# A change to a kernel

A Trainium2 kernel in Tile. Each change is traced through the code before it is run; then its result is given, and at the end why.

## The inputs

From the reference program:

~~~python
D_MODEL = 2048
BATCH = 1
SEQ = 512
DEPTH = 1
ML_HEADS = 8
ML_QK_DIM = D_MODEL // 2 // ML_HEADS
ML_V_DIM = D_MODEL // ML_HEADS
ML_QK_WIDTH = ML_HEADS * ML_QK_DIM
ML_WIDTH = ML_HEADS * ML_V_DIM
GATE_SOFTCAP = 15.0
DN_HEADS = 16
DN_HEAD_DIM = D_MODEL // DN_HEADS
DN_WIDTH = DN_HEADS * DN_HEAD_DIM
CONV_WIDTH = 4
CHUNK = 64
NORM_EPS = 1e-6
IN_SIZES = (ML_QK_WIDTH, ML_QK_WIDTH, ML_WIDTH, ML_WIDTH, ML_WIDTH, ML_HEADS, ML_HEADS,
            3 * DN_WIDTH, DN_WIDTH, DN_HEADS, DN_HEADS,
            D_MODEL, D_MODEL)
IN_DIM = sum(IN_SIZES)
OUT_DIM = ML_WIDTH + DN_WIDTH
kernel_name = "hybrid_mlstm_gdn_gated_merge"
_drawn_inputs = setup_inputs
def setup_inputs(seed: int = 0) -> dict:
    key = jax.random.key(seed)
    ks = jax.random.split(key, 13)
    x = jax.random.normal(ks[0], (BATCH, SEQ, D_MODEL), jnp.float32)
    norm_w = 1.0 + 0.05 * jax.random.normal(ks[1], (DEPTH, D_MODEL), jnp.float32)
    w_in = jax.random.normal(ks[2], (DEPTH, D_MODEL, IN_DIM), jnp.float32) * D_MODEL ** -0.5
    ml_i_bias = 0.1 * jax.random.normal(ks[3], (DEPTH, ML_HEADS), jnp.float32)
    ml_f_bias = 3.0 + 0.5 * jax.random.normal(ks[4], (DEPTH, ML_HEADS), jnp.float32)
    ml_norm_w = 1.0 + 0.05 * jax.random.normal(ks[5], (DEPTH, ML_WIDTH), jnp.float32)
    dn_conv_w = jax.random.normal(ks[6], (DEPTH, CONV_WIDTH, 3 * DN_WIDTH), jnp.float32) * CONV_WIDTH ** -0.5
    dn_a_log = jnp.log(jax.random.uniform(ks[7], (DEPTH, DN_HEADS), jnp.float32, 1.0, 16.0))
    dt = jnp.exp(jax.random.uniform(ks[8], (DEPTH, DN_HEADS), jnp.float32,
                                    math.log(1e-3), math.log(1e-1)))
    dn_dt_bias = dt + jnp.log(-jnp.expm1(-dt))
    dn_norm_w = 1.0 + 0.05 * jax.random.normal(ks[9], (DEPTH, DN_HEAD_DIM), jnp.float32)
    w_out = jax.random.normal(ks[10], (DEPTH, OUT_DIM, D_MODEL), jnp.float32) * OUT_DIM ** -0.5
    final_norm_w = 1.0 + 0.05 * jax.random.normal(ks[11], (D_MODEL,), jnp.float32)
    return {"x": x, "norm_w": norm_w, "w_in": w_in, "ml_i_bias": ml_i_bias,
            "ml_f_bias": ml_f_bias, "ml_norm_w": ml_norm_w, "dn_conv_w": dn_conv_w,
            "dn_a_log": dn_a_log, "dn_dt_bias": dn_dt_bias, "dn_norm_w": dn_norm_w,
            "w_out": w_out, "final_norm_w": final_norm_w}
def setup_inputs(seed=0):
    import zlib
    import numpy as np
    out = dict(_drawn_inputs(seed))
    spreads = {}
    factors = {'ml_i_bias': 64.0, 'ml_norm_w': 8.0, 'dn_norm_w': 4.613}
    for name, (base, spread) in spreads.items():
        noise = np.random.default_rng([zlib.crc32(name.encode()), seed]).standard_normal(out[name].shape)
        drawn = base * np.exp(spread * noise) if base else spread * noise
        out[name] = __import__('jax').numpy.asarray(drawn.astype(out[name].dtype))
    for name, factor in factors.items():
        out[name] = (out[name] * factor).astype(out[name].dtype)
    return out
~~~

## The kernel

This version passes the check below. Parts that the changes do not touch are left out, as marked.

~~~python
from contextlib import ExitStack
import concourse.bass as bass
import concourse.tile as tile
from concourse import mybir
from concourse.masks import make_identity
from concourse._compat import with_exitstack
F32 = mybir.dt.float32
F32R = mybir.dt.float32r
AF = mybir.ActivationFunctionType
ALU = mybir.AluOpType
PSUM = bass.MemoryType.PSUM
DRAM = bass.MemoryType.DRAM
P = 128
S = 512
NC = S // P
D = 2048
KT = D // P
NB = 256
KP = 2
NO = 512
NRAW, NSPL = 4, 4
RAHEAD, SAHEAD = 4, 3
PRIO = 1500
# ... lines 24 to 30 stand in the diff
ML_Q, ML_K, ML_V, ML_O, ML_Z = 0, 1024, 2048, 4096, 6144
ML_I = 8192
DN_Q, DN_K, DN_V, DN_Z = 8208, 10256, 12304, 14352
DN_B = 16400
# ... lines 35 to 40 stand in the diff
def hybrid_block(
    ctx: ExitStack,
    tc: tile.TileContext,
    x: bass.AP,
    norm_w: bass.AP,
    w_in: bass.AP,
    ml_i_bias: bass.AP,
# ... lines 48 to 51 left out
    dn_dt_bias: bass.AP,
    dn_norm_w: bass.AP,
    w_out: bass.AP,
    final_norm_w: bass.AP,
    out: bass.AP,
):
    nc = tc.nc
# ... lines 59 to 69 stand in the diff
    G.memset(ones2, 1.0)
    convc = cp.tile([P, 192], F32, tag="convc", name="convc")
    normc = cp.tile([P, 33], F32, tag="normc", name="normc")
    bia = cp.tile([P, 96], F32, tag="bia", name="bia")
    def load_params(tp, psp):
        nr = tp.tile([33, P], F32, tag="prow", name="nrow")
        nc.sync.dma_start(nr[0:16, :], norm_w.rearrange("(a p) -> a p", p=P))
# ... lines 77 to 80 left out
        for i in range(2):
            cr = tp.tile([96, P], F32, tag="crow", name=f"crow{i}", bufs=2)
            nc.sync.dma_start(cr, cv[i * 96:(i + 1) * 96, :])
            crs.append(cr)
        o = 0
        for ap, n in ((ml_i_bias, MLH), (ml_f_bias, MLH), (dn_a_log, DNH), (dn_dt_bias, DNH)):
            nc.sync.dma_start(bia[:, o:o + n], ap.partition_broadcast(P))
            o += n
        pt = psp.tile([P, 512], F32, tag="wk", name="pprm")
        T.transpose(pt[:, 0:33], nr, ident[0:33, 0:33])
        for i in range(2):
            T.transpose(pt[:, 64 + 96 * i:160 + 96 * i], crs[i], ident[0:96, 0:96])
        V.tensor_copy(normc[:, 0:16], pt[:, 0:16])
        V.tensor_scalar(out=normc[:, 16:32], in0=pt[:, 16:32], scalar1=0.25, scalar2=None, op0=ALU.mult)
        V.tensor_scalar(out=normc[:, 32:33], in0=pt[:, 32:33], scalar1=0.5, scalar2=None, op0=ALU.mult)
        V.tensor_scalar(out=convc, in0=pt[:, 64:256], scalar1=0.5, scalar2=None, op0=ALU.mult)
    def split_hi(hi, src):
# ... lines 98 to 136 stand in the diff
    def next_w(kind, c, k):
# ... lines 138 to 146 stand in the diff
        return tc.high_priority(offset=level * PRIO)
    clock = {"t": 0}
    active = []
    def start(gen, wait=0):
        active.append([gen, clock["t"] + wait])
    def tick():
        clock["t"] += 1
        for r in list(active):
            if r[1] <= clock["t"]:
                try:
                    r[1] = clock["t"] + (next(r[0]) or 2)
                except StopIteration:
# ... lines 159 to 201 stand in the diff
        return ps
    def proj_wide(col0, ps):
# ... lines 204 to 215 stand in the diff
    xts = []
    for c in range(NC):
        xt = p0.tile([P, D], F32, tag=f"x{c}", name=f"xt{c}")
        for i in range(2):
            nc.sync.dma_start(xt[:, i * HD:(i + 1) * HD], x[c * P:(c + 1) * P, i * HD:(i + 1) * HD])
        xts.append(xt)
    load_params(p0, psw)
    for _ in range(2):
        load_raw()
    wg = p0.tile([P, KT, 48], F32, tag="wg", name="wg")
    wgp = p0.tile([P, KT, 112], F32R, tag="wgp", name="wgp")
    wgh, wgl = wgp[:, :, 0:48], wgp[:, :, 64:112]
    G.memset(wgp[:, :, 48:64].bitcast(F32), 0.0)
    nc.sync.dma_start(wg[:, :, 0:16], w_in[:, ML_I:ML_I + 16].rearrange("(k p) n -> p k n", p=P))
    nc.sync.dma_start(wg[:, :, 16:48], w_in[:, DN_B:DN_B + 32].rearrange("(k p) n -> p k n", p=P))
    ss = p0.tile([P, NC, 2], F32, tag="ss", name="ss")
    rs = p0.tile([P, NC], F32, tag="rs", name="rs")
    mhalf = cp.tile([P, NC], F32, tag="mhalf", name="mhalf")
    G.memset(mhalf, -0.5)
    half = cp.tile([P, 2, NC], F32, tag="half", name="half")
    G.memset(half, 0.5)
    for c in range(NC):
        xt = xts[c]
        jk = p0.tile([P, HD], F32, tag="jk", name="jk", bufs=2)
        A.activation(jk, xt[:, 0:HD], AF.Square, accum_out=ss[:, c, 0:1])
        jv = p0.tile([P, HD], F32, tag="jv", name="jv", bufs=2)
        V.scalar_tensor_tensor(out=jv, in0=xt[:, HD:D], scalar=1.0, in1=xt[:, HD:D], op0=ALU.mult, op1=ALU.mult,
                               accum_out=ss[:, c, 1:2])
        V.tensor_tensor(out=rs[:, c:c + 1], in0=ss[:, c, 0:1], in1=ss[:, c, 1:2], op=ALU.add)
        V.tensor_scalar(out=rs[:, c:c + 1], in0=rs[:, c:c + 1], scalar1=1.0 / D, scalar2=EPS,
                        op0=ALU.mult, op1=ALU.add)
        G.tensor_tensor(out=rs[:, c:c + 1], in0=rs[:, c:c + 1], in1=mhalf[:, c:c + 1], op=ALU.pow)
# ... lines 248 to 281 stand in the diff
    emcol = cp.tile([P, NC, MLH], F32, tag="emcol", name="emcol")
    ngam = cp.tile([P, NC, DNH], F32, tag="ngam", name="ngam")
# ... lines 284 to 289 stand in the diff
        sml = wk.tile([P, 10, NC, 24], F32, tag="big", name="sml", bufs=2)
        gt = wk.tile([P, NC, 48], F32, tag="big", name="gt", bufs=2)
        V.tensor_copy(gt, pgt[:, :, 0:48])
        V.tensor_tensor(out=gt, in0=gt, in1=pgt[:, :, 64:112], op=ALU.add)
        tb = sml[:, 0, :, 0:16]
        A.activation(tb, gt[:, :, 16:32], AF.Tanh, scale=0.5)
        V.tensor_scalar(out=beta, in0=tb, scalar1=0.5, scalar2=0.5, op0=ALU.mult, op1=ALU.add)
        cf = sml[:, 1, :, 0:16]
        V.tensor_tensor(out=cf, in0=gt[:, :, 0:16], in1=bia[:, 0:16].unsqueeze(1).to_broadcast([P, NC, 16]), op=ALU.add)
        A.activation(cf, cf, AF.Tanh, scale=1.0 / CAP)
        y, e, z, z2, sr, sp = (sml[:, i] for i in range(2, 8))
        V.tensor_scalar(out=y[:, :, 0:8], in0=cf[:, :, 8:16], scalar1=-CAP, scalar2=None, op0=ALU.mult)
        V.tensor_tensor(out=y[:, :, 8:24], in0=gt[:, :, 32:48], in1=bia[:, 32:48].unsqueeze(1).to_broadcast([P, NC, 16]), op=ALU.add)
        V.tensor_scalar(out=cf[:, :, 0:8], in0=cf[:, :, 0:8], scalar1=CAP, scalar2=None, op0=ALU.mult)
        V.scalar_tensor_tensor(out=e, in0=y, scalar=-1.0, in1=y, op0=ALU.mult, op1=ALU.max)
        A.activation(e, e, AF.Exp, scale=-1.0)
        V.tensor_scalar(out=z, in0=e, scalar1=2.0, scalar2=None, op0=ALU.add)
        V.reciprocal(z, z)
        V.tensor_tensor(out=z, in0=z, in1=e, op=ALU.mult)
        V.tensor_tensor(out=z2, in0=z, in1=z, op=ALU.mult)
        V.tensor_scalar(out=sr, in0=z2, scalar1=2.0 / 17.0, scalar2=2.0 / 15.0, op0=ALU.mult, op1=ALU.add)
        for n in (13, 11, 9, 7, 5, 3, 1):
            V.tensor_tensor(out=sr, in0=sr, in1=z2, op=ALU.mult)
            V.tensor_scalar(out=sr, in0=sr, scalar1=2.0 / n, scalar2=None, op0=ALU.add)
        V.tensor_tensor(out=sr, in0=sr, in1=z, op=ALU.mult)
        V.scalar_tensor_tensor(out=sp, in0=y, scalar=0.0, in1=sr, op0=ALU.max, op1=ALU.add)
        V.tensor_scalar(out=sp[:, :, 0:8], in0=sp[:, :, 0:8], scalar1=-1.0, scalar2=None, op0=ALU.mult)
        ea = sml[:, 8, 0, 0:16]
        A.activation(ea, bia[:, 16:32], AF.Exp)
        V.scalar_tensor_tensor(out=sp[:, :, 8:24], in0=sp[:, :, 8:24], scalar=-1.0,
                               in1=ea.unsqueeze(1).to_broadcast([P, NC, 16]), op0=ALU.mult, op1=ALU.mult)
        yield 10
        pri = psw.tile([P, S], F32, tag="wk", name="pri")
        prf = psw.tile([P, S], F32, tag="wk", name="prf")
        prg = pso.tile([P, S], F32, tag="o", name="prg")
        for c in range(NC):
            tsl = slice(c * P, (c + 1) * P)
            T.transpose(pri[0:MLH, tsl], cf[:, c, 0:8], ident)
            T.transpose(prf[0:MLH, tsl], sp[:, c, 0:8], ident)
            T.transpose(prg[0:DNH, tsl], sp[:, c, 8:24], ident)
        def row(n, name, tag="g"):
            return wk.tile([n, S], F32, tag=tag, name=name, bufs=2 if tag == "dm" else 4)
# ... lines 332 to 339 left out
        V.tensor_tensor_scan(out=gam, data0=msk, data1=gr, initial=0.0, op0=ALU.mult, op1=ALU.add)
        nc.scalar.dma_start(rows_d[16:32, :], gam)
        V.tensor_tensor_scan(out=br, data0=msk[0:MLH, :], data1=fr, initial=0.0, op0=ALU.mult, op1=ALU.add)
        V.tensor_tensor_scan(out=mr, data0=fr, data1=ir, initial=0.0, op0=ALU.add, op1=ALU.max)
        nr, iw, ar, er = row(MLH, "nr", "ke"), row(MLH, "iw", "vn"), row(MLH, "ar", "vn"), row(MLH, "er", "vn")
        V.tensor_tensor(out=nr, in0=br, in1=mr, op=ALU.subtract)
        V.tensor_tensor(out=ar, in0=ir, in1=br, op=ALU.subtract)
        A.activation(er, mr, AF.Exp, scale=-1.0)
# ... lines 348 to 353 left out
        pc = psw.tile([P, NC, 32], F32, tag="wk", name="pc")
        for c in range(NC):
            tsl = slice(c * P, (c + 1) * P)
            T.transpose(pc[:, c, 16:32], gam[:, tsl], ident[0:DNH, 0:DNH])
            T.transpose(pc[:, c, 0:8], ar[:, tsl], ident[0:MLH, 0:MLH])
            T.transpose(pc[:, c, 8:16], er[:, tsl], ident[0:MLH, 0:MLH])
        A.activation(negeg, pc[:, :, 16:32], AF.Exp)
        V.tensor_scalar(out=ngam, in0=pc[:, :, 16:32], scalar1=-1.0, scalar2=None, op0=ALU.mult)
        V.tensor_scalar(out=negeg, in0=negeg, scalar1=-1.0, scalar2=None, op0=ALU.mult)
# ... lines 363 to 366 left out
    for i in range(NYP):
        t = wk.tile([P, S + 3], F32, tag=f"yp{i}", name=f"yp{i}", bufs=1)
        G.memset(t[:, 0:3], 0.0)
        yps.append(t)
    for i in range(NTB):
        t = wk.tile([P, NC, P], F32, tag=f"tb{i}", name=f"tb{i}", bufs=1)
        G.memset(t, 0.0)
        tbs.append(t)
        t = wk.tile([64, NC, 64], F32, tag=f"ta{i}", name=f"ta{i}", bufs=1)
        G.memset(t, 0.0)
        tas.append(t)
    cnt = {"yp": 0, "tb": 0}
    def row_bcast(r, name):
        t = wk.tile([P, NC, P], F32, tag="rb", name=name, bufs=3)
        nc.sync.dma_start(t.rearrange("p c t -> p (c t)"), rows_d[r, :].partition_broadcast(P))
        return t
    def bc(col, n):
        return col.unsqueeze(2).to_broadcast([P, NC, n])
    def conv_silu(ps, ct, dst):
        yp = yps[cnt["yp"] % NYP]
        cnt["yp"] += 1
        with urgent():
            A.copy(yp[:, 3:S + 3], ps)
        V.tensor_scalar(out=dst, in0=yp[:, 3:S + 3], scalar1=convc[:, 144 + ct:145 + ct], scalar2=None, op0=ALU.mult)
        for j in (2, 1, 0):
            V.scalar_tensor_tensor(out=dst, in0=yp[:, j:j + S], scalar=convc[:, 48 * j + ct:48 * j + ct + 1], in1=dst,
                                   op0=ALU.mult, op1=ALU.add)
# ... lines 394 to 406 stand in the diff
            with urgent():
                A.activation(jk, pk[:, c, :], AF.Square, accum_out=dst[:, c:c + 1])
    def dn_front_k(hs, kq, u):
        for j in range(2):
            h = hs[j]
            rb = row_bcast(16 + h, "gb")
            dm = wk.tile([P, NC, P], F32, tag="dm", name="dm")
            G.affine_select(out=dm, in_=rb, pattern=[[0, NC], [1, P]], channel_multiplier=-1, base=0,
                            compare_op=ALU.is_ge, fill=-1e30)
            A.activation(rb, rb, AF.Exp)
            ge = wk.tile([P, NC], F32, tag="ge", name="ge", bufs=4)
            V.tensor_copy(ge, rb[:, :, P - 1])
            for c in range(NC):
                A.activation(dm[:, c, :], dm[:, c, :], AF.Exp, bias=ngam[:, c, h:h + 1])
            u["dm"].append((dm, rb, ge))
        nk = wk.tile([P, 2, NC], F32, tag="nk", name="nk")
        cs = wk.tile([P, 2, NC], F32, tag="cs", name="cs")
        for j in range(2):
            pk = psw.tile([P, NC, P], F32, tag="wk", name="pkt")
            for c in range(NC):
                T.transpose(pk[:, c, :], kq[j][:, 0, c * P:(c + 1) * P], ident)
            token_norms(pk, nk[:, j, :])
            ke = wk.tile([P, NC, P], F32, tag="ke", name="ke", bufs=4)
            with urgent():
                A.copy(ke, pk)
            u["ke"].append(ke)
            yield 1
        V.tensor_scalar(out=nk, in0=nk, scalar1=EPS, scalar2=None, op0=ALU.add)
        V.reciprocal(cs, nk)
        for j in range(2):
            V.tensor_tensor(out=cs[:, j, :], in0=cs[:, j, :], in1=beta[:, :, hs[j]], op=ALU.mult)
        u["nk"] = nk
        for j in range(2):
            dm, eg, ge = u["dm"][j]
            G.tensor_tensor(out=dm, in0=dm, in1=bc(cs[:, j, :], P), op=ALU.mult)
            ke = u["ke"][j]
            G.tensor_tensor(out=ke, in0=ke, in1=bc(dm[:, :, P - 1], P), op=ALU.mult)
        G.tensor_tensor(out=nk, in0=nk, in1=half, op=ALU.pow)
        yield 3
        ld = dr.tile([2 * NC, 4, BS, BS], F32, tag="ld", name="ld", bufs=2)
        for j in range(2):
            aq = wk.tile([P, NC, 2, P], F32, tag="aq", name="aq", bufs=4)
            u["aq"].append(aq)
            pk = psw.tile([P, NC, P], F32, tag="wk", name="pk")
            for c in range(NC):
                tsl = slice(c * P, (c + 1) * P)
                T.matmul(pk[:, c, :], kq[j][:, 0, tsl], kq[j][:, 0, tsl], start=True, stop=True)
            with urgent():
                V.tensor_tensor(out=aq[:, :, 0, :], in0=pk, in1=u["dm"][j][0], op=ALU.mult)
# ... lines 456 to 485 left out
    def dn_front_q(hs, kq, u):
        qe = wk.tile([P, 2, NC], F32, tag="qe", name="qe")
        for j in range(2):
            pk = psw.tile([P, NC, P], F32, tag="wk", name="pqt")
# ... lines 490 to 493 left out
        V.tensor_scalar(out=qe, in0=qe, scalar1=EPS, scalar2=EPS * P, op0=ALU.add, op1=ALU.mult)
        u["qe"] = qe
        for j in range(2):
            pk = psw.tile([P, NC, P], F32, tag="wk", name="pqk")
            for c in range(NC):
                tsl = slice(c * P, (c + 1) * P)
# ... lines 500 to 507 left out
    def dn_back(j, hs, kq, u):
        h = hs[j]
        aq, qt, ke, ge = u["aq"][j], u["qt"][j], u["ke"][j], u["dm"][j][2]
        nk, qe = u["nk"], u["qe"]
        pv = psw.tile([P, NC, P], F32, tag="wk", name="pvt")
# ... lines 513 to 528 left out
        p1 = psw.tile([P, NC, BS], F32, tag="wk", name="p1")
# ... lines 530 to 539 left out
        p2 = psw.tile([P, 2, NC, BS], F32, tag="wk", name="p2")
# ... lines 541 to 552 left out
        p3 = psw.tile([P, NC, 64], F32, tag="wk", name="p3")
# ... lines 554 to 559 left out
        p4 = psw.tile([P, NC, 64], F32, tag="wk", name="p4")
# ... lines 561 to 568 left out
        for c in range(NC):
            tsl = slice(c * P, (c + 1) * P)
# ... lines 571 to 573 left out
                pr = psw.tile([P, P], F32, tag="wk", name="pr")
# ... lines 575 to 581 left out
            pw = psw.tile([P, P], F32, tag="wk", name="pw")
# ... lines 583 to 587 left out
            if c < NC - 1:
                pst = psw.tile([P, P], F32, tag="wk", name="pst")
                T.matmul(pst, ke[:, c, :], w, start=True, stop=True)
                sn = wk.tile([P, P], F32, tag="st", name="st", bufs=4)
                with urgent():
                    if st is None:
                        V.tensor_copy(sn, pst)
                    else:
                        V.scalar_tensor_tensor(out=sn, in0=st, scalar=ge[:, c:c + 1], in1=pst,
                                               op0=ALU.mult, op1=ALU.add)
            T.matmul(po[:, c, :], aq[:, c, 1, :], w, start=(st is None), stop=True)
            if c < NC - 1:
                st = sn
                yield 2
        jk = wk.tile([P, P], F32, tag="jk", name="jk", bufs=1)
        for c in range(NC):
            with urgent():
                A.activation(jk, po[:, c, :], AF.Square, accum_out=ssq[:, c:c + 1])
        with urgent():
            V.scalar_tensor_tensor(out=ssq, in0=ssq, scalar=1.0 / P, in1=qe[:, j, :], op0=ALU.mult, op1=ALU.add)
        rsd = wk.tile([P, NC], F32, tag="rsd", name="rsd")
        G.tensor_tensor(out=rsd, in0=ssq, in1=mhalf, op=ALU.pow)
        os_ = wk.tile([P, NC, P], F32, tag="os", name="os")
        with urgent():
            V.tensor_tensor(out=os_, in0=po, in1=bc(rsd, P), op=ALU.mult)
        yield 7
        pt = psw.tile([P, S], F32, tag="wk", name="pot")
        for c in range(NC):
            T.transpose(pt[:, c * P:(c + 1) * P], os_[:, c, :], ident)
        ht = u["g"][j]
        with urgent():
            V.scalar_tensor_tensor(out=ht, in0=pt, scalar=normc[:, 32:33], in1=ht, op0=ALU.mult, op1=ALU.mult)
        nc.sync.dma_start(h_d[KT + h], ht)
    def dn_unit(p):
        hs = (2 * p, 2 * p + 1)
        dcol = p * NB
        u = {"aq": [], "qt": [], "ke": [], "vt": [], "g": [], "dm": []}
        kq = [wk.tile([P, 2, S], F32, tag="kq", name=f"kq{h}", bufs=4) for h in hs]
        ps = proj_cm(DN_K + dcol)
        for j in range(2):
            conv_silu(ps[j], 16 + hs[j], kq[j][:, 0, :])
        start(dn_front_k(hs, kq, u), KWAIT)
        ps = proj_cm(DN_Q + dcol)
        for j in range(2):
            conv_silu(ps[j], hs[j], kq[j][:, 1, :])
        start(dn_front_q(hs, kq, u), QWAIT)
        ps = proj_cm(DN_V + dcol)
        for j in range(2):
# ... lines 636 to 648 stand in the diff
        rb = row_bcast(h, "nrb")
        iwb = row_bcast(8 + h, "iwb")
        em = wk.tile([P, NC, P], F32, tag="dm", name="em")
        G.affine_select(out=em, in_=rb, pattern=[[0, NC], [1, P]], channel_multiplier=-1, base=0,
                        compare_op=ALU.is_ge, fill=-1e30)
        for c in range(NC):
            A.activation(em[:, c, :], em[:, c, :], AF.Exp, bias=acol[:, c, h:h + 1])
        yield 4
        psc = psw.tile([P, NC, P], F32, tag="wk", name="psc")
        for c in range(NC):
            tsl = slice(c * P, (c + 1) * P)
            T.matmul(psc[:, c, :], kT[:, tsl], qT[:, tsl], start=True, stop=True)
        w = wk.tile([P, NC, P], F32, tag="vn", name="wm", bufs=4)
        with urgent():
            V.tensor_tensor(out=w, in0=psc, in1=em, op=ALU.mult)
        we = wk.tile([P, NC], F32, tag="we", name="we")
        G.tensor_copy(we, em[:, :, P - 1])
        de = wk.tile([P, NC], F32, tag="de", name="de")
        G.tensor_copy(de, iwb[:, :, P - 1])
        qi = qT.rearrange("p (c t) -> p c t", t=P)
        G.tensor_tensor(out=qi, in0=qi, in1=iwb, op=ALU.mult)
        u["em"].append((w, we, de, qi))
    def ml_rec(j, hs, kq, u):
        h = hs[j]
        v1 = u["v1"][j]
        kT = kq[j][:, 0, :]
        w, we, de, qi = u["em"][j]
        pk = psw.tile([P, NC, P], F32, tag="wk", name="mpk")
# ... lines 677 to 679 left out
        with urgent():
            V.tensor_tensor(out=kw, in0=pk, in1=bc(we, P), op=ALU.mult)
        yield 2
        hm = [wk.tile([P, NC, P], F32, tag="os", name="hm") for _ in range(2)]
        c1 = None
        for c in range(NC):
            pn = pso.tile([P, NB + 1], F32, tag="o", name="pnum")
# ... lines 687 to 690 left out
            if c < NC - 1:
                pcs = psw.tile([P, NB + 1], F32, tag="wk", name="pcs")
                T.matmul(pcs, kw[:, c, :], v1[:, c, :], start=True, stop=True)
                cn = wk.tile([P, NB + 1], F32, tag="c1", name="c1")
                with urgent():
                    if c1 is None:
                        V.tensor_copy(cn, pcs)
                    else:
                        V.scalar_tensor_tensor(out=cn, in0=c1, scalar=de[:, c:c + 1], in1=pcs,
                                               op0=ALU.mult, op1=ALU.add)
                c1 = cn
            jk = wk.tile([P, NB], F32, tag="jk", name="mjk", bufs=1)
            sm = wk.tile([P, 4], F32, tag="sm", name="sm", bufs=4)
            with urgent():
                A.activation(jk, pn[:, 0:NB], AF.Square, accum_out=sm[:, 0:1])
                V.tensor_copy(sm[:, 1:2], pn[:, NB:NB + 1])
# ... lines 707 to 711 left out
                V.scalar_tensor_tensor(out=sm[:, 2:3], in0=sm[:, 0:1], scalar=1.0 / NB, in1=sm[:, 2:3],
                                       op0=ALU.mult, op1=ALU.add)
                G.tensor_tensor(out=sm[:, 3:4], in0=sm[:, 2:3], in1=mhalf[:, 0:1], op=ALU.pow)
# ... lines 715 to 717 left out
            yield 4 if c < NC - 1 else 7
        u["hm"][j] = hm
    def ml_fin(j, hs, u):
        h = hs[j]
        hm = u["hm"][j]
        for i in range(2):
            pt = psw.tile([P, S], F32, tag="wk", name="mpt")
            for c in range(NC):
                T.transpose(pt[:, c * P:(c + 1) * P], hm[i][:, c, :], ident)
            kt = 2 * h + i
            ht = u["g"][j][i]
            with urgent():
                V.scalar_tensor_tensor(out=ht, in0=pt, scalar=normc[:, 16 + kt:17 + kt], in1=ht,
                                       op0=ALU.mult, op1=ALU.mult)
            nc.sync.dma_start(h_d[kt], ht)
            yield 2
    def ml_both(hs, kq, u):
        for j in range(2):
            yield from ml_prep(j, hs, kq, u)
# ... lines 737 to 749 stand in the diff
        ps = proj_cm(ML_K + qcol)
# ... lines 751 to 768 stand in the diff
            v1 = wk.tile([P, NC, NB + 1], F32, tag="aq", name="v1", bufs=4)
            G.memset(v1[:, :, NB:NB + 1], 1.0)
            u["v1"].append(v1)
        for c in range(NC):
# ... lines 773 to 785 stand in the diff
        hl[base] = pool.tile([P, KT * S + (120 if base else 0)], F32R, tag="hl", name=f"hl{base}")[:, 0:KT * S].rearrange("p (k s) -> p k s", s=S)
        for k in range(KT):
            raw = wp.tile([P, S], F32, tag="wr", name="hr")
            nc.sync.dma_start(raw, h_d[base + k])
            split_hi(hh[base][:, k, :], raw)
            split_lo(hl[base][:, k, :], raw, hh[base][:, k, :])
            yield step
    def load_x(hf):
        for c in range(NC):
            for i in range(2):
                nc.sync.dma_start(hf[:, c, i * HD:(i + 1) * HD], x[c * P:(c + 1) * P, i * HD:(i + 1) * HD])
                yield 6
    h1s = ctx.enter_context(ExitStack())
    closed = False
    for b in range(GNARROW + (2 * D - GNARROW * NB) // NO):
        if b < GNARROW:
            ps = proj_tm(GATE + b * NB)
            for i in range(2):
                tg = wp.tile([P, 2, NB], F32, tag="tg", name="tgs", bufs=3)
                with urgent():
                    A.activation(tg, ps[i], AF.Tanh, scale=0.5)
                nc.sync.dma_start(tg_d[2 * i:2 * i + 2, :, b * NB:(b + 1) * NB].rearrange("c p n -> p c n"), tg)
        else:
            g0 = GNARROW * NB + (b - GNARROW) * NO
            ps = [pool.tile([P, NO], F32, tag=t, name="pg4") for pool, t in banks[(b - GNARROW + 1) % 2]]
            proj_wide(GATE + g0, ps)
            for c in range(NC):
                tg = wp.tile([P, NO], F32, tag="tg", name="tgw", bufs=3)
                with urgent():
                    A.activation(tg, ps[c], AF.Tanh, scale=0.5)
                nc.sync.dma_start(tg_d[c, :, g0:g0 + NO], tg)
        if not active and not closed:
            closed = True
            wks.close()
            h1p = h1s.enter_context(tc.tile_pool(name="h1p", bufs=1))
            start(load_h(h1p, 0, 6))
            bp = h1s.enter_context(tc.tile_pool(name="bp", bufs=1))
# ... lines 823 to 836 left out
    for nb in range(D // NO):
        nsl = slice(nb * NO, (nb + 1) * NO)
        for br in range(2):
            base = br * KT
            ps = [pool.tile([P, NO], F32, tag=t, name="py") for pool, t in banks[1 - br]]
            tgs = []
            for c in range(NC):
                pool, t = (wp, "tg") if br == 0 or c == 3 else (bp, "tgb")
                tg = pool.tile([P, NO], F32, tag=t, name="tgl", bufs=3)
                nc.sync.dma_start(tg, tg_d[c, :, br * D + nb * NO:br * D + (nb + 1) * NO])
                tgs.append(tg)
            def products(kt, c, hi, lo):
                tsl = slice(c * P, (c + 1) * P)
# ... lines 850 to 863 left out
            for c in range(NC):
                tg = tgs[c]
# ... lines 866 to 874 left out
        V.reduce_sum(out=rf[:, c:c + 1], in_=ssf[:, c, :], axis=mybir.AxisListType.X)
        V.tensor_scalar(out=rf[:, c:c + 1], in0=rf[:, c:c + 1], scalar1=1.0 / D, scalar2=EPS,
                        op0=ALU.mult, op1=ALU.add)
        G.tensor_tensor(out=rf[:, c:c + 1], in0=rf[:, c:c + 1], in1=mhalf[:, 0:1], op=ALU.pow)
        A.mul(hf[:, c, 0:HD], hf[:, c, 0:HD], rf[:, c:c + 1])
        nc.sync.dma_start(out[c * P:(c + 1) * P, 0:HD], hf[:, c, 0:HD])
        V.tensor_scalar(out=hf[:, c, HD:D - NO], in0=hf[:, c, HD:D - NO], scalar1=rf[:, c:c + 1], scalar2=None, op0=ALU.mult)
        V.scalar_tensor_tensor(out=hf[:, c, D - NO:D], in0=hf[:, c, D - NO:D], scalar=rf[:, c:c + 1], in1=fw[:, D - NO:D],
                               op0=ALU.mult, op1=ALU.mult)
# ... lines 884 to 886 left out
def kernel(**inputs):
# ... lines 888 to 892 left out
    for name in _INS:
# ... lines 894 to 897 left out
        args.append(nc.dram_tensor(f"in_{name}_dram", a.shape, mybir.dt.from_np(a.dtype), kind="ExternalInput").ap())
# ... lines 899 to 903 left out
~~~

## The check

Each version is built for the chip and then run in the instruction-level simulator with its race detector on. The run must end, and the outputs must be finite and agree with the reference within bounds. A version can fail by a data race, a semaphore race, a deadlock, NaN or inf, wrong values, a read of memory that it has not written, or a refusal by the build. The simulator fills memory that was never written with NaN and refuses most reads of bytes that still belong to an earlier tile. Tile gives a tile its slot at its first write; tiles of one tag take their slots in the order in which the code first writes them, while other ready work may be reordered; a deadlock over slots is found when the kernel is built.

## Change 1, to the kernel above

~~~diff
--- before.py
+++ after.py
@@ -24,7 +24,7 @@
 GNARROW = 4
 GLAG = 3
 KLAST = 4
-KWAIT, QWAIT = 4, 8
+KWAIT, QWAIT, BWAIT = 4, 8, 20
 EPS = 1e-6
 CAP = 15.0
 MLH, DNH = 8, 16
@@ -35,6 +35,12 @@
 GATE = 16432
 BS = 32
 NSYS = 32
+KP8 = KT // 2
+ZBLOCKS = [("z", DN_Z + p * NB, KT + 2 * p) for p in range(DNH // 2)]
+for _h in range(MLH):
+    ZBLOCKS += [("mz", ML_Z + _h * NB, 2 * _h), ("mo", ML_O + _h * NB, 2 * _h)]
+NPLAIN = 2
+NRAW8, NSPL8 = 3, 4
 UNITS = [("m", 0), ("d", 0), ("d", 1), ("m", 1), ("d", 2), ("d", 3),
          ("m", 2), ("d", 4), ("d", 5), ("m", 3), ("d", 6), ("d", 7)]
 @with_exitstack
@@ -59,11 +65,11 @@
     ctx.enter_context(tc.manual_schedule(engines={mybir.EngineType.PE}))
     V, A, G, T = nc.vector, nc.scalar, nc.gpsimd, nc.tensor
     cp = ctx.enter_context(tc.tile_pool(name="cp", bufs=1))
-    wp = ctx.enter_context(tc.tile_pool(name="wp", bufs=4))
     dr = ctx.enter_context(tc.tile_pool(name="dr", bufs=1, space=DRAM))
     rows_d = dr.tile([32, S], F32, tag="rows", name="rows_d")
     h_d = dr.tile([2 * KT, P, S], F32, tag="hd", name="h_d")
     tg_d = dr.tile([NC, P, 2 * D], F32, tag="tgd", name="tg_d")
+    g_d = dr.tile([2 * KT, P, S], F32, tag="gd", name="g_d")
     ident = cp.tile([P, P], F32, tag="ident", name="ident")
     make_identity(nc, ident)
     ones2 = cp.tile([P, 2], F32, tag="ones2", name="ones2")
@@ -98,39 +104,61 @@
         A.copy(hi, src)
     def split_lo(lo, src, hi):
         V.tensor_tensor(out=lo, in0=src, in1=hi.bitcast(F32), op=ALU.subtract)
-    plan = []
+    plan = [("i" if b < NPLAIN else "s", z[1], k) for b, z in enumerate(ZBLOCKS) for k in range(KP8)]
+    nfirst = len(plan)
     for kind, p in UNITS:
         if kind == "d":
-            cols = [b + p * NB for b in (DN_K, DN_Q, DN_V, DN_Z)]
+            cols = [b + p * NB for b in (DN_K, DN_Q, DN_V)]
             wide = []
         else:
-            c0 = 2 * p * NB
-            cols = [ML_Q + p * NB, ML_K + p * NB, ML_Z + c0, ML_O + c0, ML_Z + c0 + NB, ML_O + c0 + NB]
-            wide = [ML_V + c0]
-        plan += [("i", c, k) for c in cols for k in range(0, KT, KP)]
+            cols = [ML_Q + p * NB, ML_K + p * NB]
+            wide = [ML_V + 2 * p * NB]
+        plan += [("i", c, k) for c in cols for k in range(KP8)]
         plan += [("w", c, k) for c in wide for k in range(KT)]
-    plan += [("i", GATE + b * NB, k) for b in range(GNARROW) for k in range(0, KT, KP)]
+    plan += [("i", GATE + b * NB, k) for b in range(GNARROW) for k in range(KP8)]
     plan += [("w", c, k) for c in range(GATE + GNARROW * NB, GATE + 2 * D, NO) for k in range(KT)]
     plan += [("o", nb * NO, br * KT + k) for nb in range(D // NO) for br in range(2) for k in range(KT)]
     raws, parts = [], []
     used = [0]
+    pools = {}
+    limit = [nfirst]
+    w_pairs = w_in.rearrange("(h k p) n -> k p h n", h=2, p=P)
     def load_raw():
         kind, c, k = plan[len(raws)]
-        if kind == "i":
-            src, nk, n = w_in[k * P:(k + KP) * P, c:c + NB], KP, NB
+        if kind in "is":
+            src, nk, n = w_pairs[k][:, :, c:c + NB], KP, NB
         elif kind == "w":
-            src, nk, n = w_in[k * P:(k + 1) * P, c:c + NO], 1, NO
+            src, nk, n = w_in[k * P:(k + 1) * P, c:c + NO].rearrange("(k p) n -> p k n", p=P), 1, NO
         else:
-            src, nk, n = w_out[k * P:(k + 1) * P, c:c + NO], 1, NO
+            src, nk, n = w_out[k * P:(k + 1) * P, c:c + NO].rearrange("(k p) n -> p k n", p=P), 1, NO
+        wp = pools["wp"]
         with tc.high_priority(offset=2 * PRIO if len(raws) > RAHEAD else 0):
-            raw = wp.tile([P, nk, n], F32, tag="wr", name="wr", bufs=NRAW)
-            nc.sync.dma_start(raw, src.rearrange("(k p) n -> p k n", p=P))
-        raws.append((raw, nk, n))
+            if len(raws) < nfirst:
+                raw8 = wp.tile([P, 8, P], F32, tag="wr", name="wr8", bufs=NRAW8)
+                raw = raw8[:, 0:4, :].rearrange("p (k j) n -> p k (j n)", k=2)
+            else:
+                raw8 = None
+                raw = wp.tile([P, nk, n], F32, tag="wr", name="wr", bufs=NRAW)
+            nc.sync.dma_start(raw, src)
+        raws.append((raw8 if kind == "s" else raw, nk, n))
     def split_next():
         raw, nk, n = raws[len(parts)]
+        wp = pools["wp"]
         with tc.high_priority(offset=2 * PRIO if len(parts) > SAHEAD else 0):
-            hi = wp.tile([P, nk, n], F32R, tag="wh", name="wh", bufs=NSPL)
-            lo = wp.tile([P, nk, n], F32R, tag="wl", name="wl", bufs=NSPL)
+            if plan[len(parts)][0] == "s":
+                G.tensor_tensor(out=raw[:, 4:5, :], in0=raw[:, 0:1, :], in1=raw[:, 1:2, :], op=ALU.subtract)
+                G.tensor_tensor(out=raw[:, 6:7, :], in0=raw[:, 2:3, :], in1=raw[:, 0:1, :], op=ALU.subtract)
+                G.tensor_tensor(out=raw[:, 5:6, :], in0=raw[:, 2:3, :], in1=raw[:, 4:5, :], op=ALU.subtract)
+                G.tensor_tensor(out=raw[:, 7:8, :], in0=raw[:, 3:4, :], in1=raw[:, 5:6, :], op=ALU.subtract)
+                raw = raw[:, 1:8, :]
+                hl = wp.tile([P, 2, 7, P], F32R, tag="wh", name="wh7", bufs=NSPL8)
+                hi, lo = hl[:, 0], hl[:, 1]
+            elif len(parts) < nfirst:
+                hl = wp.tile([P, 2, 7 * P], F32R, tag="wh", name="wh8", bufs=NSPL8)
+                hi, lo = (hl[:, i, 0:nk * n].rearrange("p (k n) -> p k n", k=nk) for i in range(2))
+            else:
+                hi = wp.tile([P, nk, n], F32R, tag="wh", name="wh", bufs=NSPL)
+                lo = wp.tile([P, nk, n], F32R, tag="wl", name="wl", bufs=NSPL)
             split_hi(hi, raw)
             split_lo(lo, raw, hi)
         parts.append((hi, lo))
@@ -138,9 +166,9 @@
         i = used[0]
         assert plan[i] == (kind, c, k)
         used[0] += 1
-        while len(raws) < min(len(plan), i + RAHEAD + 1):
+        while len(raws) < min(limit[0], i + (NRAW8 if i < nfirst else RAHEAD) + 1):
             load_raw()
-        while len(parts) < min(len(plan), i + SAHEAD + 1):
+        while len(parts) < min(limit[0], i + SAHEAD + 1):
             split_next()
         return parts[i]
     def urgent(level=1):
@@ -159,43 +187,47 @@
                     active.remove(r)
     ups = ExitStack()
     up = ups.enter_context(tc.tile_pool(name="up", bufs=1, side="right"))
-    uh = up.tile([P, KT, S], F32R, tag="uh", name="uh")
-    ul = up.tile([P, KT * S + 120], F32R, tag="ul", name="ul")[:, 0:KT * S].rearrange("p (k s) -> p k s", s=S)
+    uu = up.tile([P, 2 * KT * S + 120], F32R, tag="uu", name="uu")[:, 0:2 * KT * S]
+    uu = uu.rearrange("p (k h r t) -> p k h r t", k=KT, h=2, r=2)
+    def u_all(r, kt):
+        return uu[:, kt, :, r, :]
+    def u_tile(r, kt, c):
+        return uu[:, kt, c // 2, r, (c % 2) * P:(c % 2 + 1) * P]
     pss = ctx.enter_context(ExitStack())
-    psj = pss.enter_context(tc.tile_pool(name="psj", bufs=3, space=PSUM))
-    psw = pss.enter_context(tc.tile_pool(name="psw", bufs=3, space=PSUM))
-    pso = pss.enter_context(tc.tile_pool(name="pso", bufs=2, space=PSUM))
-    banks = (((psj, "pj"),) * 3 + ((psw, "wk"),), ((psw, "wk"),) * 2 + ((pso, "o"),) * 2)
-    vbanks = ((psj, "pj"), (pso, "o"), (psj, "pj"), (psj, "pj"))
+    def open_banks():
+        psj = pss.enter_context(tc.tile_pool(name="psj", bufs=3, space=PSUM))
+        psw = pss.enter_context(tc.tile_pool(name="psw", bufs=3, space=PSUM))
+        pso = pss.enter_context(tc.tile_pool(name="pso", bufs=2, space=PSUM))
+        return psj, psw, pso
+    psj, psw, pso = open_banks()
     def proj_cm(col0, before=None):
         ps = [psj.tile([P, S], F32, tag="pj", name="pj") for _ in range(2)]
-        for kt0 in range(0, KT, KP):
-            hi, lo = next_w("i", col0, kt0)
+        for k0 in range(KP8):
+            hi, lo = next_w("i", col0, k0)
             if before is not None:
+                before(k0)
+            for j in range(2):
+                o = ps[j].rearrange("p (h t) -> p h t", h=2)
                 for k in range(KP):
-                    before(kt0 + k)
-            for j in range(2):
-                for k in range(KP):
-                    kt = kt0 + k
+                    kt = k0 + KP8 * k
                     wsl = slice(j * P, (j + 1) * P)
-                    T.matmul(ps[j], hi[:, k, wsl], uh[:, kt, :], start=(kt == 0), stop=False)
-                    T.matmul(ps[j], hi[:, k, wsl], ul[:, kt, :], start=False, stop=False)
-                    T.matmul(ps[j], lo[:, k, wsl], uh[:, kt, :], start=False, stop=(kt == KT - 1))
+                    T.matmul(o, hi[:, k, wsl], u_all(0, kt), start=(kt == 0), stop=False)
+                    T.matmul(o, hi[:, k, wsl], u_all(1, kt), start=False, stop=False)
+                    T.matmul(o, lo[:, k, wsl], u_all(0, kt), start=False, stop=(kt == KT - 1))
                 tick()
         return ps
     def proj_tm(col0):
         ps = [psj.tile([P, 2, NB], F32, tag="pj", name="pjt") for _ in range(2)]
-        for kt0 in range(0, KT, KP):
-            hi, lo = next_w("i", col0, kt0)
+        for k0 in range(KP8):
+            hi, lo = next_w("i", col0, k0)
             for c in range(NC):
                 for k in range(KP):
-                    kt = kt0 + k
+                    kt = k0 + KP8 * k
                     o = ps[c // 2][:, c % 2, :]
-                    tsl = slice(c * P, (c + 1) * P)
-                    T.matmul(o, uh[:, kt, tsl], hi[:, k, :], start=(kt == 0 and c % 2 == 0), stop=False,
+                    T.matmul(o, u_tile(0, kt, c), hi[:, k, :], start=(kt == 0 and c % 2 == 0), stop=False,
                              skip_group_check=True)
-                    T.matmul(o, uh[:, kt, tsl], lo[:, k, :], start=False, stop=False, skip_group_check=True)
-                    T.matmul(o, ul[:, kt, tsl], hi[:, k, :], start=False, stop=(kt == KT - 1),
+                    T.matmul(o, u_tile(0, kt, c), lo[:, k, :], start=False, stop=False, skip_group_check=True)
+                    T.matmul(o, u_tile(1, kt, c), hi[:, k, :], start=False, stop=(kt == KT - 1),
                              skip_group_check=True)
                 if c % 2:
                     tick()
@@ -204,12 +236,13 @@
         for kt in range(KT):
             hi, lo = next_w("w", col0, kt)
             for c in range(NC):
-                tsl = slice(c * P, (c + 1) * P)
-                T.matmul(ps[c], uh[:, kt, tsl], hi[:, 0, :], start=(kt == 0), stop=False)
-                T.matmul(ps[c], uh[:, kt, tsl], lo[:, 0, :], start=False, stop=False)
-                T.matmul(ps[c], ul[:, kt, tsl], hi[:, 0, :], start=False, stop=(kt == KT - 1))
+                T.matmul(ps[c], u_tile(0, kt, c), hi[:, 0, :], start=(kt == 0), stop=False)
+                T.matmul(ps[c], u_tile(0, kt, c), lo[:, 0, :], start=False, stop=False)
+                T.matmul(ps[c], u_tile(1, kt, c), hi[:, 0, :], start=False, stop=(kt == KT - 1))
                 if c % 2:
                     tick()
+    w1s = ExitStack()
+    pools["wp"] = w1s.enter_context(tc.tile_pool(name="wp1", bufs=1))
     p0s = ExitStack()
     p0 = p0s.enter_context(tc.tile_pool(name="p0", bufs=1))
     HD = D // 2
@@ -248,34 +281,131 @@
         V.tensor_scalar(out=xt[:, 0:HD], in0=xt[:, 0:HD], scalar1=rs[:, c:c + 1], scalar2=None, op0=ALU.mult)
         A.mul(xt[:, HD:D], xt[:, HD:D], rs[:, c:c + 1])
     def make_u(kt):
-        pool, tg = ((psw, "wk"), (pso, "o"))[kt % 2]
+        pool, tg = ((psw, "wk"), (pso, "o"))[kt // KP8]
         pt = pool.tile([P, S], F32, tag=tg, name="put")
         for c in range(NC):
             T.transpose(pt[:, c * P:(c + 1) * P], xts[c][:, kt * P:(kt + 1) * P], ident)
-        A.activation(uh[:, kt, :], pt, AF.Copy, scale=normc[:, kt:kt + 1])
-        V.scalar_tensor_tensor(out=ul[:, kt, :], in0=pt, scalar=normc[:, kt:kt + 1],
-                               in1=uh[:, kt, :].bitcast(F32), op0=ALU.mult, op1=ALU.subtract)
+        pt = pt.rearrange("p (h t) -> p h t", h=2)
+        A.activation(u_all(0, kt), pt, AF.Copy, scale=normc[:, kt:kt + 1])
+        V.scalar_tensor_tensor(out=u_all(1, kt), in0=pt, scalar=normc[:, kt:kt + 1],
+                               in1=u_all(0, kt).bitcast(F32), op0=ALU.mult, op1=ALU.subtract)
     UA = 2
-    for kt in range(UA):
-        make_u(kt)
+    korder = [k + KP8 * i for k in range(KP8) for i in range(2)]
+    for i in range(UA):
+        make_u(korder[i])
     pgr = psw.tile([P, S], F32, tag="wk", name="pgr")
-    def gate_products(kt):
-        T.matmul(pgr[0:112, :], wgp[:, kt, :], uh[:, kt, :], start=(kt == 0), stop=False, skip_group_check=True)
-        T.matmul(pgr[0:48, :], wgh[:, kt, :], ul[:, kt, :], start=False, stop=(kt == KT - 1), skip_group_check=True)
-    def first_block(kt):
-        if kt == 1:
-            split_hi(wgh, wg)
-            split_lo(wgl, wg, wgh)
-        if kt + UA < KT:
-            make_u(kt + UA)
-        if kt >= GLAG:
-            gate_products(kt - GLAG)
-    ps_first = proj_cm(plan[0][1], before=first_block)
-    for kt in range(KT - GLAG, KT):
-        gate_products(kt)
-    gr0 = wp.tile([112, S], F32, tag="tg", name="gr0", bufs=3)
+    pgr3 = pgr.rearrange("p (h t) -> p h t", h=2)
+    def gate_products(i):
+        kt = korder[i]
+        T.matmul(pgr3[0:112], wgp[:, kt, :], u_all(0, kt), start=(kt == 0), stop=False, skip_group_check=True)
+        T.matmul(pgr3[0:48], wgh[:, kt, :], u_all(1, kt), start=False, stop=(kt == KT - 1), skip_group_check=True)
+    def first_block(k0):
+        for i in (2 * k0, 2 * k0 + 1):
+            if i == 1:
+                split_hi(wgh, wg)
+                split_lo(wgl, wg, wgh)
+            if i + UA < KT:
+                make_u(korder[i + UA])
+            if i >= GLAG:
+                gate_products(i - GLAG)
+    gr_d = dr.tile([112, S], F32, tag="grd", name="gr_d")
+    ps = proj_cm(plan[0][1], before=first_block)
+    for i in range(KT - GLAG, KT):
+        gate_products(i)
+    gr0 = p0.tile([112, S], F32, tag="gr0", name="gr0")
     A.copy(gr0, pgr[0:112, :])
+    nc.sync.dma_start(gr_d, gr0)
     p0s.close()
+    f1s = ExitStack()
+    f1 = f1s.enter_context(tc.tile_pool(name="f1", bufs=1))
+    ss_u = f1.tile([P, KP8, 4, 2, NB], F32R, tag="su", name="su")
+    def make_sums():
+        for k in range(KP8):
+            a = f1.tile([P, 2, 2, NB], F32, tag="c", name="ua", bufs=3)
+            for i in range(2):
+                kt = k + KP8 * i
+                V.tensor_tensor(out=a[:, i], in0=u_all(0, kt).bitcast(F32), in1=u_all(1, kt).bitcast(F32), op=ALU.add)
+            b = f1.tile([P, 4, NB], F32, tag="th", name="us", bufs=2)
+            G.tensor_tensor(out=b[:, 0], in0=a[:, 0, 1], in1=a[:, 1, 1], op=ALU.add)
+            G.tensor_tensor(out=b[:, 2], in0=a[:, 0, 0], in1=a[:, 0, 1], op=ALU.subtract)
+            G.tensor_tensor(out=b[:, 1], in0=b[:, 0], in1=a[:, 0, 0], op=ALU.subtract)
+            G.tensor_tensor(out=b[:, 3], in0=a[:, 1, 0], in1=b[:, 1], op=ALU.subtract)
+            split_hi(ss_u[:, k, :, 0, :], b)
+            split_lo(ss_u[:, k, :, 1, :], b, ss_u[:, k, :, 0, :])
+            yield 2
+    PRODUCTS = (((0, 0), 0), ((0, 1), 2), (1, 4), (2, 5), ((1, 1), 6), (0, 3), (3, 1))
+    def left(what, k):
+        if isinstance(what, tuple):
+            return uu[:, k + KP8 * what[1], what[0]]
+        return ss_u[:, k, what]
+    gz = {}
+    def silu_out(kind, kt, q):
+        th = f1.tile([P, 4, NB], F32, tag="th", name="thq", bufs=2)
+        A.activation(th, q, AF.Tanh, scale=0.5)
+        if kind == "mo":
+            g = gz.pop(kt)
+            V.scalar_tensor_tensor(out=g, in0=th, scalar=1.0, in1=g, op0=ALU.add, op1=ALU.mult)
+        else:
+            g = f1.tile([P, 4, NB], F32, tag="c", name="gq", bufs=3)
+            V.scalar_tensor_tensor(out=g, in0=th, scalar=1.0, in1=q, op0=ALU.add, op1=ALU.mult)
+        if kind == "mz":
+            gz[kt] = g
+        else:
+            for j in range(2):
+                nc.sync.dma_start(g_d[kt + j].rearrange("p (h t) -> p h t", h=2), g[:, 1 - j:4:2, :])
+    def plain_block(kind, kt, ps):
+        q = f1.tile([P, 4, NB], F32, tag="e", name="qp", bufs=1)
+        for j in range(2):
+            with urgent():
+                A.copy(q[:, 1 - j:4:2, :], ps[j].rearrange("p (h t) -> p h t", h=2))
+        silu_out(kind, kt, q)
+    def fast_block(kind, col, kt, pf):
+        r = [pf.tile([P, 2, NB], F32, tag="r", name="r") for _ in range(7)]
+        for k in range(KP8):
+            hi, lo = next_w("s", col, k)
+            for i, (a, b) in enumerate(PRODUCTS):
+                x = left(a, k)
+                T.matmul(r[i], hi[:, b, :], x, start=(k == 0), stop=False, skip_group_check=True)
+                T.matmul(r[i][:, 0, :], lo[:, b, :], x[:, 0, :], start=False, stop=(k == KP8 - 1), skip_group_check=True)
+            tick()
+        e = f1.tile([P, 7, 2, NB], F32, tag="e", name="e", bufs=1)
+        for i in range(7):
+            with urgent():
+                if i % 3 == 2:
+                    V.tensor_copy(e[:, i], r[i])
+                else:
+                    A.copy(e[:, i], r[i])
+        m, f = e[:, :, 0, :], e[:, :, 1, :]
+        V.tensor_tensor(out=m, in0=m, in1=f, op=ALU.add)
+        def add(o, a, b, n=1):
+            a = a.unsqueeze(1).to_broadcast([P, n, NB])
+            V.tensor_tensor(out=f[:, o:o + n, :], in0=a, in1=m[:, b:b + n, :], op=ALU.add)
+        add(2, m[:, 0], 1, 2)
+        add(0, f[:, 3], 5)
+        add(1, f[:, 3], 3)
+        add(3, f[:, 0], 6)
+        add(4, f[:, 1], 4, 2)
+        silu_out(kind, kt, f[:, 2:6, :])
+    start(make_sums())
+    for b in range(NPLAIN):
+        kind, col, kt = ZBLOCKS[b]
+        if b:
+            ps = proj_cm(col)
+        plain_block(kind, kt, ps)
+    while active:
+        tick()
+    pss.close()
+    pf = pss.enter_context(tc.tile_pool(name="pf", bufs=8, space=PSUM))
+    for kind, col, kt in ZBLOCKS[NPLAIN:]:
+        fast_block(kind, col, kt, pf)
+    f1s.close()
+    w1s.close()
+    pss.close()
+    psj, psw, pso = open_banks()
+    banks = (((psj, "pj"),) * 3 + ((psw, "wk"),), ((psw, "wk"),) * 2 + ((pso, "o"),) * 2)
+    vbanks = ((psj, "pj"), (pso, "o"), (psj, "pj"), (psj, "pj"))
+    wp = pools["wp"] = ctx.enter_context(tc.tile_pool(name="wp", bufs=4))
+    limit[0] = len(plan)
     wks = ExitStack()
     wk = wks.enter_context(tc.tile_pool(name="wkp", bufs=2))
     acol = cp.tile([P, NC, MLH], F32, tag="acol", name="acol")
@@ -284,6 +414,9 @@
     negeg = cp.tile([P, NC, DNH], F32, tag="negeg", name="negeg")
     beta = cp.tile([P, NC, DNH], F32, tag="beta", name="beta")
     def gates():
+        gr0 = wp.tile([112, S], F32, tag="tg", name="gr0", bufs=3)
+        nc.sync.dma_start(gr0, gr_d)
+        yield 3
         pgt = psw.tile([P, NC, 112], F32, tag="wk", name="pgt")
         for c in range(NC):
             T.transpose(pgt[:, c, :], gr0[:, c * P:(c + 1) * P], ident[0:112, 0:112])
@@ -394,13 +527,6 @@
         th = wk.tile([P, S], F32, tag="th", name="th", bufs=3)
         A.activation(th, dst, AF.Tanh)
         V.scalar_tensor_tensor(out=dst, in0=th, scalar=1.0, in1=dst, op0=ALU.add, op1=ALU.mult)
-    def silu2(ps, dst):
-        th = wk.tile([P, S], F32, tag="th", name="thz", bufs=3)
-        with urgent():
-            A.copy(dst, ps)
-        with urgent():
-            A.activation(th, ps, AF.Tanh, scale=0.5)
-        V.scalar_tensor_tensor(out=dst, in0=th, scalar=1.0, in1=dst, op0=ALU.add, op1=ALU.mult)
     def token_norms(pk, dst):
         jk = wk.tile([P, P], F32, tag="jk", name="njk", bufs=1)
         for c in range(NC):
@@ -636,13 +762,12 @@
             vt = wk.tile([P, S], F32, tag="vn", name="vt", bufs=4)
             conv_silu(ps[j], 32 + hs[j], vt)
             u["vt"].append(vt)
-        ps = proj_cm(DN_Z + dcol)
         for j in range(2):
             g = wk.tile([P, S], F32, tag="g", name="gz", bufs=4)
-            silu2(ps[j], g)
+            nc.sync.dma_start(g, g_d[KT + hs[j]])
             u["g"].append(g)
-        start(dn_back(0, hs, kq, u), 4)
-        start(dn_back(1, hs, kq, u), 5)
+        start(dn_back(0, hs, kq, u), BWAIT)
+        start(dn_back(1, hs, kq, u), BWAIT + 1)
     def ml_prep(j, hs, kq, u):
         h = hs[j]
         kT, qT = kq[j][:, 0, :], kq[j][:, 1, :]
@@ -737,13 +862,12 @@
         for j in range(2):
             yield from ml_rec(j, hs, kq, u)
             yield from ml_fin(j, hs, u)
-    def ml_unit(p, ps=None):
+    def ml_unit(p):
         hs = (2 * p, 2 * p + 1)
         qcol, vcol = p * NB, 2 * p * NB
         u = {"v1": [], "em": [], "g": [], "hm": {}}
         kq = [wk.tile([P, 2, S], F32, tag="kq", name=f"mkq{h}", bufs=4) for h in hs]
-        if ps is None:
-            ps = proj_cm(ML_Q + qcol)
+        ps = proj_cm(ML_Q + qcol)
         for j in range(2):
             with urgent():
                 A.mul(kq[j][:, 1, :], ps[j], float(P) ** -0.5)
@@ -751,18 +875,6 @@
         for j in range(2):
             with urgent():
                 A.copy(kq[j][:, 0, :], ps[j])
-        for j in range(2):
-            g = [wk.tile([P, S], F32, tag="g", name="mg", bufs=4) for _ in range(2)]
-            ps = proj_cm(ML_Z + vcol + j * NB)
-            for i in range(2):
-                silu2(ps[i], g[i])
-            ps = proj_cm(ML_O + vcol + j * NB)
-            for i in range(2):
-                th = wk.tile([P, S], F32, tag="th", name="tho", bufs=3)
-                with urgent():
-                    A.activation(th, ps[i], AF.Tanh, scale=0.5)
-                V.scalar_tensor_tensor(out=g[i], in0=th, scalar=1.0, in1=g[i], op0=ALU.add, op1=ALU.mult)
-            u["g"].append(g)
         ps = [pool.tile([P, NO], F32, tag=t, name="pv4") for pool, t in vbanks]
         proj_wide(ML_V + vcol, ps)
         for j in range(2):
@@ -773,13 +885,18 @@
             for j in range(2):
                 with urgent():
                     A.copy(u["v1"][j][:, c, 0:NB], ps[c][:, j * NB:(j + 1) * NB])
+        for j in range(2):
+            g = [wk.tile([P, S], F32, tag="g", name="mg", bufs=4) for _ in range(2)]
+            for i in range(2):
+                nc.sync.dma_start(g[i], g_d[2 * hs[j] + i])
+            u["g"].append(g)
         start(ml_both(hs, kq, u), 1)
     start(gates())
     for i, (kind, p) in enumerate(UNITS):
         if kind == "d":
             dn_unit(p)
         else:
-            ml_unit(p, ps_first if i == 0 else None)
+            ml_unit(p)
     hh, hl = {}, {}
     def load_h(pool, base, step):
         hh[base] = pool.tile([P, KT, S], F32R, tag="hh", name=f"hh{base}")
~~~

### Trace

1. Hunks in order.
 - Constants: BWAIT=20, KP8=8, ZBLOCKS (8 + 16 = 24 blocks), NPLAIN=2, NRAW8=3, NSPL8=4.
 - Pool `wp` is no longer opened at the top; DRAM tile `g_d` is added.
 - `plan` starts with 24*8=192 entries; the Z/O columns leave UNITS. Loads pair k-tiles k and k+8. Tags `wr` and `wh` in pool `wp1` hold the first phase.
 - `uh`/`ul` become `uu`, laid out (k h r t). PSUM pools open through `open_banks`.
 - `proj_*`, `make_u` and `gate_products` are re-indexed.
 - New first phase: `make_sums`, `plain_block`, `fast_block`, PSUM pool `pf`, and `gr_d` for gate rows.
 - `gates` reloads `gr0`; `dn_unit` and `ml_unit` load g from `g_d`; `silu2` goes.

2. Plan against use. Unit d consumes DN_K, DN_Q, DN_V; unit m consumes ML_Q, ML_K, then ML_V wide. The plan lists the same order. `proj_cm` calls `next_w("i", col0, k0)` with k0 0..7, matching `range(KP8)`; `fast_block` asks for "s", and NPLAIN=2 marks blocks 0 and 1 as "i". The assert holds at entries 0, 100 (block 12, k=4) and 191.

3. Weight rows. `"(h k p) n -> k p h n"` puts row h*1024+k*128+p in pair k, so h is k-tile k+8h. The consumer uses `kt = k0 + KP8 * k`. First trip gives kt 0 and 8, last gives 7 and 15. `start=(kt == 0)` is first and `stop=(kt == KT - 1)` last.

4. Does every u tile exist before its product? `korder` is 0,8,1,9,..,7,15. Two are made beforehand, and `first_block(k0)` makes entries up to 2k0+3 before the matmuls use 2k0 and 2k0+1. `gate_products` trails by 3, and the last three run after the loop, with kt 15 last. `wgh` is split at i=1, before the first use at i=3. Columns 48:64 of `wgp` come from the G.memset. Covered.

5. Layout of uu: `u_all(r, kt)` is [P,2,256] with h stride 512, viewed against `ps[j]` as [P,2,256]. `u_tile(r,kt,c)` takes h=c//2 and offset (c%2)*128; c=3 gives tokens 384..511. One output is 512 fp32, one bank, as the Trainium skill's PSUM page requires.

6. Ring slots. After the loops at i=0, raws 0..3 have been loaded through three `wr` slots. Raw 3 waits for raw 0, which split 0 alone reads; split 0 needs no later raw, so no cycle. Parts 0..3 fill four `wh` slots; at i=1 part 4 needs slot 0, whose last matmuls belong to part 0, already issued. At i=191 `limit[0]`=192 stops prefetch, so nothing is taken in `wp1` past its closing. At 192 the new `wp` starts with old NRAW/NSPL values and `len(parts) < nfirst` false.

7. Algebra. Weight slots 0..3 are w0=W00, w1=W01, w2=W10, w3=W11 (k-half, column-half). Then slot4=w0-w1, slot6=w2-w0, slot5=w2-w0+w1, slot7=w3-w2+w0-w1. The slice 1:8 gives b: 0=w1, 1=w2, 2=w3, 3=w0-w1, 4=w2-w0+w1, 5=w2-w0, 6=w3-w2+w0-w1. With A,B token half 0 and C,D token half 1, `b` in `make_sums` is C+D, C+D-A, A-C, A+B-C-D.
 Products: r0=A w1, r1=B w3, r2=(C+D-A)(w2-w0+w1), r3=(A-C)(w2-w0), r4=D·slot7, r5=(C+D)(w0-w1), r6=(A+B-C-D)w2.

8. Recombination. f2=r0+r1=A w1+B w3. f3=r0+r2, f0=f3+r5, f1=f3+r3=D(w2-w0+w1)+C w1. f3=f0+r6=A w0+B w2. f4=f1+r4=C w1+D w3; f5=f1+r5=C w0+D w2. The slice 2:6 is h0j1, h0j0, h1j1, h1j0. `g[:, 1 - j:4:2, :]` takes rows 1,3 for j=0. `plain_block` stores in that same order. Are the f rows free? `m = m + f` has consumed them first. A wrong sign was suspected; none exists.

9. Hi/lo. x is [P, r, 256], so `hi` times x fills both halves of one bank; `lo` times x[:,0] adds to half 0. Start is on the first matmul alone, and the second finds its bits set. m+f gives hi·hi+lo·hi+hi·lo, as before. The sums cost some magnitude in fp32, modest against a model bound.

10. Legality: the G operations touch only SBUF (`raw`, a, b). PSUM is read by V and A, one PSUM input each. `tensor_tensor` of F32R views uses bitcast. DMA touches SBUF and DRAM only.

11. Tags of f1: `c` has three slots; one mz result lives until its mo, leaving two. `th` has two, `e` one. `pf` has eight banks and seven live r, so r0 of the next block takes the eighth and the rest wait for copies of the previous block, which need no later matmul.

12. Space: uu 66016; wp1 3*4096+4*7168=40960; f1 65536+12288+8192+14336=100352. Sum 207328 of about 208 KiB. The printed cp tiles: 512+8+768+132+384+16+32+128+256+128+256+256=2876, and slightly more padded. Total about 210.2 thousand, some 2.7 KB spare; unprinted cp tiles could only be guessed at. The p0 period is smaller.

13. g_d: z writes KT+2p+j, read as `g_d[KT + hs[j]]`; mo writes 2h+j, read as `g_d[2 * hs[j] + i]`. All 32 rows are written in phase one before any read; Tile orders the DMAs through the DRAM tile. `gr_d` likewise, and `gates` waits on its own load.

14. Slots in the second phase: units d shrink from 64 to 48 ticks. dn_back starts at V+20, which equals old Z 16+4. Tag `kq` has four slots: m1's pair takes d0's. Counting from d0's start, d0's backs begin at 68 and 69; m1's Q projection ends at 112, then `A.mul` writes kq. If the backs issued their kq matmuls after ML_K's second bank claim, the PE order would lock. There are about 44 ticks for it, where the old code had 76. The printed yields are 2 per chunk; much of `dn_back` is left out. d1 taking m0's pair: ml_rec's last kq use falls near tick 55 against 64, clear. d2 taking d1's pair has 60 ticks. Tag `g`: m0's last read near 65, d0's tail later; g DMAs hold no PSUM bank.

15. Weighing: indices, algebra, start flags and slots agree on printed lines. The riskiest new access is the in-place recombination feeding `g_d`, closed by `add(3, f[:, 0], 6)` and `f[:, 2:6, :]`. What remains is the tighter kq timing and the tight f1 space, neither shown to fail. The forecast is a pass, with a slot deadlock the likeliest alternative.

Verdict before the run: it passes the check (chance of passing: 73 in 100).

### Result

The version deadlocked.

~~~text
DeadlockException: Deadlock detected!
Tile gb_9168 (needed by I-9169, InstDMACopy from kernel.py::514) is waiting for a slot of tag 'rb' of pool 'wkp' (bufs=3); all of that tag's slots are held by gb_9155, iwb_8879, iwb_8939.
Tile dm_9157 (needed by I-9158, InstTensorScalarAffineSelect from kernel.py::540) is waiting for a slot of tag 'dm' (without tag= or offset=, a tile's tag is its name) of pool 'wkp' (bufs=2); all of that tag's slots are held by em_8881, em_8941.
Tile mg_8857 (needed by I-8859, InstDMACopy from kernel.py::891) is waiting for a slot of tag 'g' of pool 'wkp' (bufs=4); all of that tag's slots are held by gz_7971, gz_7973, mg_8853, mg_8854.
Tile wh_8473 (needed by I-8475, InstTensorCopy from kernel.py::104) is waiting for a slot of tag 'wh' (without tag= or offset=, a tile's tag is its name) of pool 'wp' (bufs=4); all of that tag's slots are held by wh_8351, wh_8381, wh_8411, wh_8445.
Tile pv4_8440 (needed by I-8452, InstMatmult from kernel.py::239) is waiting for a slot of tag 'o' of pool 'pso' (bufs=2); all of that tag's slots are held by po_8391, po_8403.
Tile wr_8553 (needed by I-8554, InstDMACopy from kernel.py::142) is waiting for a slot of tag 'wr' (without tag= or offset=, a tile's tag is its name) of pool 'wp' (bufs=4); all of that tag's slots are held by wr_8443, wr_8471, wr_8497, wr_8525.
If the tiles on a line above must be live at the same time, raise bufs= for their tag or give some of them another tag.
  line 1017, in kernel: with tile.TileContext(nc) as tc:
~~~

## Trying a fix

The message says that pv4_8440 waits for tag 'o' (bufs=2), held by po_8391 and po_8403, the accumulators of both `dn_back` runs of unit d1. They start 20 and 21 ticks into m1. `ml_unit` now has only Q and K, 32 ticks, ahead of V; the removed Z and O blocks gave 64 more. Since `vbanks` includes `(pso, "o")`, V's second bank needs a slot while the remaining `po` matmuls come later in the fixed PE order. The wh, wr, mg, gb and dm waits likely follow from that stall. This repair keeps V off banks held across ticks. An earlier BWAIT rests on unprinted front steps, and a `wk` bank starves others. Two `proj_tm` blocks per unit, one per head, need only `pj` banks; plan and evacuation must match.

~~~diff
--- before.py
+++ after.py
@@ -110,10 +110,7 @@
         if kind == "d":
             cols = [b + p * NB for b in (DN_K, DN_Q, DN_V)]
-            wide = []
         else:
-            cols = [ML_Q + p * NB, ML_K + p * NB]
-            wide = [ML_V + 2 * p * NB]
+            cols = [ML_Q + p * NB, ML_K + p * NB, ML_V + 2 * p * NB, ML_V + (2 * p + 1) * NB]
         plan += [("i", c, k) for c in cols for k in range(KP8)]
-        plan += [("w", c, k) for c in wide for k in range(KT)]
     plan += [("i", GATE + b * NB, k) for b in range(GNARROW) for k in range(KP8)]
     plan += [("w", c, k) for c in range(GATE + GNARROW * NB, GATE + 2 * D, NO) for k in range(KT)]
@@ -404,5 +401,4 @@
     psj, psw, pso = open_banks()
     banks = (((psj, "pj"),) * 3 + ((psw, "wk"),), ((psw, "wk"),) * 2 + ((pso, "o"),) * 2)
-    vbanks = ((psj, "pj"), (pso, "o"), (psj, "pj"), (psj, "pj"))
     wp = pools["wp"] = ctx.enter_context(tc.tile_pool(name="wp", bufs=4))
     limit[0] = len(plan)
@@ -876,14 +872,12 @@
             with urgent():
                 A.copy(kq[j][:, 0, :], ps[j])
-        ps = [pool.tile([P, NO], F32, tag=t, name="pv4") for pool, t in vbanks]
-        proj_wide(ML_V + vcol, ps)
-        for j in range(2):
+        for j in range(2):
+            ps = proj_tm(ML_V + vcol + j * NB)
             v1 = wk.tile([P, NC, NB + 1], F32, tag="aq", name="v1", bufs=4)
             G.memset(v1[:, :, NB:NB + 1], 1.0)
             u["v1"].append(v1)
-        for c in range(NC):
-            for j in range(2):
+            for c in range(NC):
                 with urgent():
-                    A.copy(u["v1"][j][:, c, 0:NB], ps[c][:, j * NB:(j + 1) * NB])
+                    A.copy(v1[:, c, 0:NB], ps[c // 2][:, c % 2, :])
         for j in range(2):
             g = [wk.tile([P, S], F32, tag="g", name="mg", bufs=4) for _ in range(2)]
~~~

V now claims two `pj` banks per head and neither `o` nor `wk`, so both `po` tiles can finish while it runs. Two blocks of 16 ticks keep the old 32, and each weight tile still has 512 columns. The first v1 is written 16 ticks earlier, after d0's `aq` should be free. The remaining risks are a second slot cycle among the compressed units, and values of the first phase, which no run has compared yet. A pass is likelier than not. Chance of passing: 77 in 100.

The patched version passed the check.

The pass confirms that moving V off tag `o` ends the deadlock, and the values agree; the patched version was not run on a chip. It cures the fault and keeps V at 32 ticks, giving up V's wide form. "a `wk` bank starves others" is unsupported: two of three slots would remain. That d0's `aq` is free when the first v1 is written rests in part on left-out lines of `dn_back`; the pass shows only that no deadlock over it arises. "each weight tile still has 512 columns" should read 2 x 256 values per partition.

## Why change 1 failed

The rule that decides the case is Tile's: a tile takes its slot at its first write, and under `tc.manual_schedule(engines={mybir.EngineType.PE})` the PE keeps the written order. A tile held across ticks must therefore get its last matmul before another block waits for its slot. Before the change the backs started 4 and 5 ticks after DN_Z, with 96 ticks ahead of V, so they were 92 and 91 ticks old when V began.

On a chip. The build stops while the instructions are being ordered, so no program exists and nothing reaches a chip.

The trace in hindsight. Step 14 went wrong. It checked the shortened schedule for tags `kq` and `g` only, noted that "dn_back starts at V+20, which equals old Z 16+4", and never set this start against the wide V block, which the change had moved 80 ticks nearer (92 to 12).

No step visited `vbanks = ((psj, "pj"), (pso, "o"), (psj, "pj"), (psj, "pj"))`, though the diff prints it. By step 14's own count, from d0's start, d1's backs begin at 116 and 117 and the wide block at 128. The printed chunk loop yields 2 three times while `po` is open; how long it stays open beyond that lies in left-out lines. Listing the holders of tag "o" at tick 128 would have raised the clash as a risk.

Step 15's claim that slots "agree on printed lines" did not cover tag "o". It named a slot deadlock as the likeliest alternative, but by way of `kq` timing. The message does not name `kq`, and the patched version keeps that timing and passes.

To carry over. When a change removes projections between a delayed generator and a later block on a manually ordered PE, or starts the generator later, recount the ticks for every tag, PSUM or SBUF, that both use. A tile whose first matmul waits for a slot blocks the later matmuls that would free it.
